# A change to a kernel

A Trainium2 kernel in Tile for eight cores. Each change is traced through the code before it is run; then its result is given, and at the end why.

## The inputs

From the reference program:

~~~python
D_MODEL = 1024
BATCH = 1
SEQ = 256
DEPTH = 2
N_A_LAYERS = DEPTH // 2
N_B_LAYERS = DEPTH - N_A_LAYERS
N_DENSE = (DEPTH + 1) // 2
N_MOE = DEPTH // 2
DN_HEADS = 8
DN_DK = 128
DN_DV = 128
DN_CONV = 4
DN_CHUNK = 64
SW_Q_HEADS = 16
SW_KV_HEADS = 4
SW_HEAD_DIM = 64
SW_WINDOW = 128
SW_BLOCK = 128
D_FF = 2816
N_EXPERTS = 8
TOP_K = 2
D_EXPERT = 2816
DEEP_ALPHA = (2 * DEPTH) ** 0.25
DEEP_BETA = (8 * DEPTH) ** -0.25
LN_EPS = 1e-5
RMS_EPS = 1e-6
kernel_name = "yoco_deltanet_swa_sink_alibi_moe_deepnorm"
_drawn_inputs = setup_float32
def setup_float32(seed: int = 0) -> dict:
    key = jax.random.key(0)
    ks = jax.random.split(key, 20)
    f32 = jnp.float32
    D = D_MODEL
    def nrm(k, shape, scale):
        return jax.random.normal(k, shape, f32) * scale
    dn_in_width = 2 * DN_HEADS * DN_DK + 2 * DN_HEADS * DN_DV + 2 * DN_HEADS
    dt = jnp.exp(jax.random.uniform(ks[3], (N_A_LAYERS, DN_HEADS), f32,
                                    math_log(1e-3), math_log(1e-1)))
    dt_bias = dt + jnp.log(-jnp.expm1(-dt))
    n_kv = SW_KV_HEADS * SW_HEAD_DIM
    w_k = nrm(ks[7], (D, n_kv), D ** -0.5)
    w_v = nrm(ks[8], (D, n_kv), D ** -0.5 * DEEP_BETA)
    return {
        "x": jax.random.normal(ks[0], (BATCH, SEQ, D), f32),
        "dn_w_in": nrm(ks[1], (N_A_LAYERS, D, dn_in_width), D ** -0.5),
        "dn_conv_w": nrm(ks[2], (N_A_LAYERS, DN_CONV, 2 * DN_HEADS * DN_DK + DN_HEADS * DN_DV), DN_CONV ** -0.5),
        "dn_a_log": jnp.log(jax.random.uniform(ks[4], (N_A_LAYERS, DN_HEADS), f32, 1.0, 16.0)),
        "dn_dt_bias": dt_bias,
        "dn_norm_w": 1.0 + nrm(ks[5], (N_A_LAYERS, DN_DV), 0.02),
        "dn_w_out": nrm(ks[6], (N_A_LAYERS, DN_HEADS * DN_DV, D), (DN_HEADS * DN_DV) ** -0.5 * DEEP_BETA),
        "w_kv_shared": jnp.concatenate([w_k, w_v], axis=1),
        "sw_w_q": nrm(ks[9], (N_B_LAYERS, D, SW_Q_HEADS * SW_HEAD_DIM), D ** -0.5),
        "sw_sinks": nrm(ks[10], (N_B_LAYERS, SW_Q_HEADS), 1.0),
        "sw_w_out": nrm(ks[11], (N_B_LAYERS, SW_Q_HEADS * SW_HEAD_DIM, D), (SW_Q_HEADS * SW_HEAD_DIM) ** -0.5 * DEEP_BETA),
        "ffn_w_gu": nrm(ks[12], (N_DENSE, D, 2 * D_FF), D ** -0.5),
        "ffn_w_down": nrm(ks[13], (N_DENSE, D_FF, D), D_FF ** -0.5 * DEEP_BETA),
        "moe_w_router": nrm(ks[14], (N_MOE, D, N_EXPERTS), D ** -0.5),
        "moe_w_gu": nrm(ks[15], (N_MOE, N_EXPERTS, D, 2 * D_EXPERT), D ** -0.5),
        "moe_w_down": nrm(ks[16], (N_MOE, N_EXPERTS, D_EXPERT, D), D_EXPERT ** -0.5 * DEEP_BETA),
        "ln_g": 1.0 + nrm(ks[17], (DEPTH, 2, D), 0.02),
        "ln_b": nrm(ks[18], (DEPTH, 2, D), 0.02),
    }
def setup_float32(seed=0):
    import zlib
    import numpy as np
    out = dict(_drawn_inputs(seed))
    spreads = {}
    factors = {'dn_norm_w': 8.0, 'sw_sinks': 4.658}
    for name, (base, spread) in spreads.items():
        noise = np.random.default_rng([zlib.crc32(name.encode()), seed]).standard_normal(out[name].shape)
        drawn = base * np.exp(spread * noise) if base else spread * noise
        out[name] = __import__('jax').numpy.asarray(drawn.astype(out[name].dtype))
    for name, factor in factors.items():
        out[name] = (out[name] * factor).astype(out[name].dtype)
    return out
def setup_inputs():
    return {k: jnp.asarray(v).astype(jnp.bfloat16) for k, v in setup_float32(0).items()}
~~~

## The kernel

This version passes the check below. Parts that the changes do not touch are left out, as marked.

~~~python
import math
import concourse.bass as bass
from concourse import mybir
BF = mybir.dt.bfloat16
F32 = mybir.dt.float32
AF = mybir.ActivationFunctionType
OP = mybir.AluOpType
AX = mybir.AxisListType
A8 = ("core_a", "core_b", "hbm")
G8 = [list(range(8))]
ALPHA = 4.0 ** 0.25
CAP = 96
NEG = -1.0e30
BUDGET = 720000
WIDE = 2000000
HEAT_AG = 30
HEAT_A2A = 12
def input_shard_spec():
    return {
        "dn_a_log": (None, A8),
        "dn_dt_bias": (None, A8),
        "sw_w_q": (None, None, A8),
        "sw_sinks": (None, A8),
        "ffn_w_down": (None, A8, None),
        "moe_w_gu": (None, A8, None, None),
        "moe_w_down": (None, A8, None, None),
    }
def dump(nc, name, ap):
    pass
def kernel(tc, ins, outs):
    nc = tc.nc
    pid = nc.partition_id()
    with tc.sbuf_pool(name="sb", bufs=1) as sb, tc.sbuf_pool(name="ov", bufs=1) as ov, tc.psum_pool(name="psum", bufs=7) as pp, tc.psum_pool(name="hot", bufs=1) as hp:
        build(tc, nc, pid, ins, outs, sb, ov, pp, hp)
def build(tc, nc, pid, ins, outs, sb, ov, pp, hotp):
    strict = [True]
    class Eng:
        def __init__(self, e):
            self.e = e
        def __getattr__(self, n):
            f = getattr(self.e, n)
            def call(*a, **k):
                r = f(*a, **k)
                if strict[0]:
                    tc.keep_in_program_order(r)
                return r
            return call
    V, S, T, P = Eng(nc.vector), Eng(nc.scalar), Eng(nc.tensor), Eng(nc.gpsimd)
    def ps(shape, dt=F32):
        return pp.tile(shape, dt, tag="ps", name="ps")
    def st(shape, dt, name):
        return sb.tile(shape, dt, name=name, tag=name)
    cur = [None, None]
    def open_phase(name):
        if cur[0] is not None:
            cur[0].__exit__(None, None, None)
        cur[0] = tc.sbuf_pool(name=name, bufs=1, reuse_waits="tile")
        cur[1] = cur[0].__enter__()
    def tt(shape, dt, name, bufs=1):
        return cur[1].tile(shape, dt, name=name, tag=name, bufs=bufs)
    open_phase("dn")
    def exchange(pairs, kind):
        with tc.collective(replica_groups=G8, shared_outs=[o for o, _ in pairs], sems=len(pairs)) as cc:
            incs = []
            for r, (o, i) in zip(cc.sems, pairs):
                if kind == "ag":
                    incs.append(cc.remote_dma_broadcast_einops(o, i, remote_sem=r, repeat="R p f -> S p R f"))
                else:
                    incs.append(cc.remote_dma_broadcast_einops(o, i, remote_sem=r, rearrange="R p S f -> S p R f"))
            for r, (o, _), inc in zip(cc.sems, pairs, incs):
                cc.wait_inc(r, inc, acquire=[o])
    def ot(shape, name, off):
        return ov.tile(shape, BF, name=name, tag=name, offset=off)
# ... lines 74 to 79 left out
    wq = st([128, 8, 128], BF, "wq")
    wkk = st([128, 8, 2, 64], BF, "wkk")
    wv = st([128, 8, 64], BF, "wv")
    wr = st([128, 8, 9], BF, "wr")
    rows = st([65, 128], BF, "rows")
    crow = st([4, 3, 128], BF, "crow")
    adt = st([128, 2], BF, "adt")
    snk = st([128, 2], BF, "snk")
    xA = [st([128, 8, 4, 32], BF, f"xA{h}") for h in range(2)]
    xB = [st([128, 8, 4, 32], BF, f"xB{h}") for h in range(2)]
    LNEXP, SILU = "natural_log_exp_and_others", "silu_and_others"
    S.preload_act_table_set(LNEXP)
    last = [None]
    def actv(*args, **kw):
        last[0] = S.activation(*args, **kw)
        return last[0]
    def order(b, a, sync=False):
        cls = mybir.DependencyClass.Sync if sync else mybir.DependencyClass.NoSync
        tc.add_manual_dep(b.ins, a.ins.name, mybir.DependencyInfo(cls, mybir.DependencyReason.DATA), reason="order")
    def preload(name):
        order(S.preload_act_table_set(name), last[0])
    dma = nc.sync.dma_start
    window = []
    budget = [WIDE]
    gate = [None]
    def bulk(out, in_):
        d = dma(out=out, in_=in_)
        n = 2
        for v in out.shape:
            n *= v
        j = len(window) - 1
        tot = n
        while j >= 0 and tot + window[j][1] <= budget[0]:
            tot += window[j][1]
            j -= 1
        if j >= 0:
            order(d, window[j][0], True)
        if gate[0] is not None:
            order(d, gate[0], True)
            gate[0] = None
        window.append((d, n))
    w_in = ins["dn_w_in"][0]
    sdma = nc.scalar.dma_start
    dma(out=x_tm[:, 0, :], in_=ins["x"][0][0:128, :])
    sdma(out=crow[:], in_=ins["dn_conv_w"][0].rearrange("w (c n) -> w c n", c=3)[:, :, bass.ds(pid * 128, 128)])
    dma(out=x_tm[:, 1, :], in_=ins["x"][0][128:256, :])
    sdma(out=adt[:, 0:1], in_=ins["dn_a_log"][0:1, :].to_broadcast([128, 1]))
    dma(out=wba[:], in_=w_in[:, 4096:4112].rearrange("(k p) c -> p k c", p=128))
    sdma(out=adt[:, 1:2], in_=ins["dn_dt_bias"][0:1, :].to_broadcast([128, 1]))
    for part in (1, 0, 2, 3):
        dma(out=w4[:, :, part, :], in_=w_in[:, bass.ds(pid * 128 + part * 1024, 128)].rearrange("(k p) c -> p k c", p=128))
    dma(out=rows[0:32, :], in_=ins["ln_g"].rearrange("l j (k p) -> (l j k) p", p=128))
    dma(out=rows[32:64, :], in_=ins["ln_b"].rearrange("l j (k p) -> (l j k) p", p=128))
    dma(out=rows[64:65, :], in_=ins["dn_norm_w"][0:1, :])
    for i in range(8):
# ... lines 135 to 147 left out
    bulk(wr[:, :, 0:8], ins["moe_w_router"][0].rearrange("(k p) c -> p k c", p=128))
    bulk(snk[:], ins["sw_sinks"][0:1, :].to_broadcast([128, 2]))
    wgc = []
    wuc = []
    gsrc = ins["moe_w_gu"][0, 0]
    dsrc = ins["moe_w_down"][0, 0]
    def load_gu(i, pool):
        for lst, base, nm in ((wgc, 0, "mg"), (wuc, 2816, "mu")):
            t = pool.tile([128, 8, 256], BF, name=f"{nm}{i}", tag=f"{nm}{i}")
            for h in range(4):
                bulk(t[:, 2 * h:2 * h + 2, :], gsrc[256 * h:256 * h + 256, base + i * 256:base + (i + 1) * 256].rearrange("(k p) c -> p k c", p=128))
            lst.append(t)
    ones = st([128, 128], BF, "ones")
    ones128 = tt([128, 128], BF, "ones128")
    onesn = st([128, 128], BF, "onesn")
    onesp = st([128, 128], BF, "onesp")
    identf = st([128, 128], F32, "identf")
    identa = st([128, 128], F32, "identa")
    ident = st([128, 128], BF, "ident")
    onesf = st([128, 128], F32, "onesf")
    ustr = st([128, 128], BF, "ustr")
# ... lines 169 to 175 left out
    hot = hotp.tile([128, 512], F32, name="hot", tag="hot")
    def heat(n):
        for _ in range(n):
            T.matmul(hot[:, 0:128], lhsT=ones[:], rhs=ones[:], start=True, stop=True)
    def aff(out, in_, pattern, base, cm, cmp, fill=0.0):
        P.affine_select(out=out, in_=in_, pattern=pattern, compare_op=cmp, fill=fill, base=base, channel_multiplier=cm)
    V.memset(ones[:], 1.0)
    P.memset(onesf[:], 1.0)
    aff(identf[:], onesf[:], [[-1, 128]], 0, 1, OP.is_equal)
    V.memset(zerof[:], 0.0)
    V.memset(one_c[:], 1.0)
# ... lines 187 to 191 left out
    V.memset(onesp[:], 1.0 / 1024)
    V.tensor_copy(ident[:], identf[:])
    mA = tt([128, 128], F32, "mA")
    mL = tt([128, 128], F32, "mL")
    mN = tt([128, 128], F32, "mN")
    mQ = tt([128, 128], F32, "mQ")
    def blk(t):
        return t[:].rearrange("p (j i) -> p j i", i=16)
    pad = tt([128, 3, 259], BF, "pad")
    aff(uincf[:], onesf[:], [[1, 128]], 0, -1, OP.is_ge)
    P.memset(pad[:, :, 0:3], 0.0)
    aff(mA[:], zerof[:], [[1, 128]], 0, -1, OP.is_gt, NEG)
    aff(blk(mA), blk(mA), [[-16, 8], [0, 16]], 0, 1, OP.is_ge, NEG)
    aff(mL[:], zerof[:], [[-1, 128]], 0, 1, OP.is_gt, -NEG)
    aff(blk(mL), blk(mL), [[16, 8], [0, 16]], 15, -1, OP.is_ge, -NEG)
    aff(blk(mN), blk(zerof), [[-16, 8], [0, 16]], -16, 1, OP.is_ge, -NEG)
    aff(mQ[:], zerof[:], [[1, 128]], 0, -1, OP.is_ge, NEG)
    heat(12)
    xT = tt([128, 8, 256], BF, "xT")
    cwc = tt([128, 12], F32, "cwc")
    for a in range(2):
        for h, cp in enumerate((V.tensor_copy, S.copy)):
            pt = ps([128, 4, 128], BF)
            for k in range(4):
                T.transpose(pt[:, k, :], x_tm[:, a, (4 * h + k) * 128:(4 * h + k + 1) * 128], ident[:])
            cp(xT[:, 4 * h:4 * h + 4, a * 128:(a + 1) * 128], pt[:])
        if a == 0:
            pc2 = ps([128, 12], BF)
            for c in range(3):
                T.transpose(pc2[:, 4 * c:4 * c + 4], crow[:, c, :], ident[0:4, 0:4])
            V.tensor_copy(cwc[:], pc2[:])
    cdiag = tt([128, 12, 128], BF, "cdiag")
    def conv_diag(part, eng):
        for i in range(part * 4, part * 4 + 4):
            if eng is S:
                S.mul(cdiag[:, i, :], ident[:], cwc[:, i:i + 1])
            else:
                eng.tensor_scalar(out=cdiag[:, i, :], in0=ident[:], scalar1=cwc[:, i:i + 1], scalar2=None, op0=OP.mult)
    wsel = tt([128, 8, 2], BF, "wsel")
    V.tensor_copy(wsel[:, :, 0:1], wba[:, :, bass.ds(pid, 1)])
    V.tensor_copy(wsel[:, :, 1:2], wba[:, :, bass.ds(pid + 8, 1)])
    conv_diag(0, P)
    conv_diag(2, P)
    P.tensor_scalar(out=identa[:], in0=identf[:], scalar1=ALPHA, scalar2=None, op0=OP.mult)
    aff(ustrf[:], onesf[:], [[1, 128]], 0, -1, OP.is_gt)
    P.tensor_copy(ustr[:], ustrf[:])
    slt = st([128, 16], F32, "slt")
    for h in range(16):
        P.memset(slt[:, h:h + 1], 2.0 ** (-8.0 * (h + 1) / 16))
    dist = st([128, 3, 128], F32, "dist")
    msk = st([128, 3, 128], F32, "msk")
    P.iota(dist[:], pattern=[[0, 3], [-1, 128]], base=0, channel_multiplier=1, allow_small_or_imprecise_dtypes=True)
    P.tensor_scalar(out=dist[:, 1, :], in0=dist[:, 1, :], scalar1=128.0, scalar2=None, op0=OP.add)
    P.memset(msk[:], 0.0)
    for b in (0, 2):
        aff(msk[:, b, :], msk[:, b, :], [[-1, 128]], 0, 1, OP.is_ge, -NEG)
    aff(msk[:, 1, :], msk[:, 1, :], [[1, 128]], 0, -1, OP.is_gt, -NEG)
    iot = st([128, 256], F32, "iot")
    P.iota(iot[:], pattern=[[1, 256]], base=1, channel_multiplier=0, allow_small_or_imprecise_dtypes=True)
    bap = ps([128, 2, 2])
    for a in range(2):
        for k in range(8):
            T.matmul(bap[:, a, :], lhsT=xT[:, k, a * 128:(a + 1) * 128], rhs=wsel[:, k, :], start=(k == 0), stop=(k == 7))
    adtf = tt([128, 2], F32, "adtf")
    ea = tt([128, 1], F32, "ea")
    nea = tt([128, 1], F32, "nea")
    vv = tt([128, 2, 2], F32, "vv")
    sa = tt([128, 2, 2], F32, "sa")
    sp = tt([128, 2, 2], F32, "sp")
    V.tensor_copy(adtf[:], adt[:])
    V.tensor_scalar(out=vv[:, :, 0:1], in0=bap[:, :, 0:1], scalar1=-1.0, scalar2=None, op0=OP.mult)
    V.tensor_scalar(out=vv[:, :, 1:2], in0=bap[:, :, 1:2], scalar1=adtf[:, 1:2], scalar2=None, op0=OP.add)
    V.scalar_tensor_tensor(out=sa[:], in0=vv[:], scalar=-1.0, in1=vv[:], op0=OP.mult, op1=OP.min)
    actv(ea[:], adtf[:, 0:1], AF.Exp)
    actv(sa[:], sa[:], AF.Exp)
    actv(sa[:], sa[:], AF.Ln, bias=one_c[:])
    V.tensor_scalar(out=nea[:], in0=ea[:], scalar1=-1.0, scalar2=None, op0=OP.mult)
    conv_diag(1, V)
    qkvT = tt([128, 3, 256], BF, "qkvT")
    hc = tt([128, 4, 256], F32, "hc")
    sg = tt([128, 4, 256], F32, "sg")
    def proj(part):
        pj = ps([128, 256])
        for k in range(8):
            T.matmul(pj[:], lhsT=w4[:, k, part, :], rhs=xT[:, k, :], start=(k == 0), stop=(k == 7))
        return pj
    def conv(part):
        cv = ps([128, 256])
        for i in range(4):
            T.matmul(cv[:], lhsT=cdiag[:, part * 4 + i, :], rhs=pad[:, part, i:i + 256], start=(i == 0), stop=(i == 3))
        return cv
    def clamp(part, src):
        V.tensor_scalar(out=hc[:, part, :], in0=src[:], scalar1=-80.0, scalar2=None, op0=OP.max)
    def sig_exp(part):
        actv(sg[:, part, :], hc[:, part, :], AF.Exp, scale=-1.0)
    def sig_ln(part):
        actv(sg[:, part, :], sg[:, part, :], AF.Ln, bias=one_c[:])
    def sig_fin(part):
        actv(sg[:, part, :], sg[:, part, :], AF.Exp, scale=-1.0)
    def silu_mul(part, out):
        P.tensor_tensor(out=out, in0=hc[:, part, :], in1=sg[:, part, :], op=OP.mult)
# ... lines 293 to 295 left out
    def l2sum(part):
        ss = ps([128, 256])
        T.matmul(ss[:], lhsT=(ones if part else ones128)[:], rhs=sq[:, part, :], start=True, stop=True)
        return ss
    def l2rs(part, ss):
        actv(rr[:, part, :], ss[:], AF.Ln, bias=(eps_rms if part else eps_q)[:])
        actv(rr[:, part, :], rr[:, part, :], AF.Exp, scale=-0.5)
    g = tt([128, 2], F32, "g")
    beta = tt([128, 2], F32, "beta")
# ... lines 305 to 309 left out
    V.tensor_copy(pad[:, 1, 3:259], pj[:])
    V.scalar_tensor_tensor(out=sp[:], in0=vv[:], scalar=0.0, in1=sa[:], op0=OP.max, op1=OP.add)
    V.tensor_scalar(out=g[:].unsqueeze(2), in0=sp[:, :, 1:2], scalar1=nea[:], scalar2=None, op0=OP.mult)
    actv(beta[:].unsqueeze(2), sp[:, :, 0:1], AF.Exp, scale=-1.0)
    preload(SILU)
    for a in range(2):
        V.tensor_scalar(out=gb[:, a, :], in0=onesf[:], scalar1=g[:, a:a + 1], scalar2=None, op0=OP.mult)
# ... lines 317 to 321 left out
    for a in range(2):
        V.tensor_scalar(out=bdg[:, a, :], in0=ident[:], scalar1=beta[:, a:a + 1], scalar2=None, op0=OP.mult)
    cv = conv(1)
    actv(qkvT[:, 1, :], cv[:], AF.Silu)
    preload(LNEXP)
    for a in range(2):
        T.matmul(gbp[:, a, :], lhsT=gb[:, a, :], rhs=uincf[:], start=True, stop=True)
    T.matmul(gbp[:, 2:4, :].rearrange("p a s -> p (a s)"), lhsT=ones[:], rhs=bdg[:].rearrange("p a s -> p (a s)"), start=True, stop=True)
    V.tensor_tensor(out=sq[:, 1, :], in0=qkvT[:, 1, :], in1=qkvT[:, 1, :], op=OP.mult)
    ss1 = l2sum(1)
    V.tensor_scalar(out=nbeta[:], in0=beta[:], scalar1=-1.0, scalar2=None, op0=OP.mult)
# ... lines 333 to 337 left out
    egr = tt([128, 128], F32, "egr")
    def expo(dst, m):
        for a in range(2):
            V.scalar_tensor_tensor(out=dst[:, a, :], in0=gbp[:, a, :], scalar=gc[:, a:a + 1], in1=m[:], op0=OP.subtract, op1=OP.add)
# ... lines 342 to 348 left out
    V.tensor_tensor(out=qkn[:, 1, :], in0=qkvT[:, 1, :], in1=rr[:, 1, :], op=OP.mult)
    V.scalar_tensor_tensor(out=fA[:], in0=eA[:], scalar=-1.0, in1=gbp[:, 2:4, :], op0=OP.mult, op1=OP.mult)
# ... lines 351 to 361 left out
    RN = []
    for a in range(2):
        p = tt([128, 2, 128], BF, f"pw{a}_0")
        V.tensor_tensor(out=p[:, 0, :], in0=gmk[a][:], in1=fA[:, a, :], op=OP.mult)
        V.scalar_tensor_tensor(out=p[:, 1, :], in0=gmk[a][:], scalar=nbeta[:, a:a + 1], in1=eL[:, a, :], op0=OP.mult, op1=OP.mult)
# ... lines 367 to 369 left out
        P.tensor_tensor(out=y[:], in0=p[:, 0, :], in1=ident[:], op=OP.add)
# ... lines 371 to 511 left out
        V.tensor_tensor(out=t[:], in0=gq[:, a, :], in1=eQ[:, a, :], op=OP.mult)
# ... lines 513 to 517 left out
    WT = tt([128, 128], BF, "WT")
# ... lines 519 to 525 left out
    V.tensor_tensor(out=v1[:], in0=uw[:, 0:128], in1=u1[:], op=OP.subtract)
# ... lines 527 to 539 left out
        V.scalar_tensor_tensor(out=oz[:, a, :], in0=oT[a][:], scalar=lnc[:, 64:65], in1=sg[:, 3, a * 128:(a + 1) * 128], op0=OP.mult, op1=OP.mult)
# ... lines 541 to 544 left out
        V.tensor_tensor(out=ogf[:, a * 128:(a + 1) * 128], in0=oz[:, a, :], in1=orr[:, a, :], op=OP.mult)
# ... lines 546 to 550 left out
    for j in range(2):
        V.scalar_tensor_tensor(out=bias[:, j, :], in0=dist[:].rearrange("p a s -> p (a s)"), scalar=slo[:, j:j + 1], in1=msk[:].rearrange("p a s -> p (a s)"), op0=OP.mult, op1=OP.add)
    snkf = st([128, 2], F32, "snkf")
    V.tensor_scalar(out=snkf[:], in0=snk[:], scalar1=-1.0, scalar2=None, op0=OP.mult)
# ... lines 555 to 561 left out
    def residual_psum(xr):
        rs = []
        for h in range(2):
            r = ps([128, 128])
            T.matmul(r[:], lhsT=identa[:], rhs=xr[:, 4 * h:4 * h + 4, :].rearrange("p k t -> p (k t)"), start=True, stop=False, skip_group_check=True)
            rs.append(r)
        return rs
    def out_proj(rs, w, o):
        for k in range(8):
            for h in range(8):
                T.matmul(rs[k // 4][:, (k % 4) * 32:(k % 4 + 1) * 32], lhsT=w[:, h, k * 128:(k + 1) * 128], rhs=o[:, h, :], start=False, stop=(h == 7), skip_group_check=True)
    def sum_parts(rs, fi):
        for h in range(2):
            for r in range(8):
                T.matmul(rs[h][:], lhsT=ident[:], rhs=fi[h][:, r, :], start=False, stop=(r == 7), skip_group_check=True)
    def layer_norm(rs, idx, name, need_f32=True):
        rb = tt([128, 2, 8, 32], BF, f"rb{name}")
        stp = [ps([128, 32]) for _ in range(2)]
        hs = [slice(0, 4), slice(4, 8)]
        r3 = [r[:].rearrange("p (k t) -> p k t", t=32) for r in rs]
        V.tensor_copy(rb[:, 0, hs[0], :], r3[0])
        actv(rb[:, 1, hs[0], :], r3[0], AF.Square)
        V.tensor_copy(rb[:, 0, hs[1], :], r3[1])
        V.tensor_tensor(out=rb[:, 1, hs[1], :], in0=rb[:, 0, hs[1], :], in1=rb[:, 0, hs[1], :], op=OP.mult)
# ... lines 586 to 588 left out
        for h in range(2):
            for k in range(8):
                T.matmul(rs[h][:].rearrange("p (k t) -> p k t", t=32), lhsT=onesn[:], rhs=rb[:, 0, k, :].unsqueeze(1).to_broadcast([128, 4, 32]), start=False, stop=(k == 7), skip_group_check=True)
        va = tt([128, 32], F32, f"va{name}")
        actv(va[:], stp[0][:], AF.Square)
        V.tensor_tensor(out=va[:], in0=stp[1][:], in1=va[:], op=OP.subtract)
        rs_ = tt([128, 32], F32, f"rs{name}")
        actv(rs_[:], va[:], AF.Ln, bias=eps_ln[:])
        actv(rs_[:], rs_[:], AF.Exp, scale=-0.5)
        rc = tt([128, 8, 32], F32, f"rc{name}")
        rn = tt([128, 8, 32], F32, f"rn{name}")
        yb = [st([128, 4, 32], BF, f"yb{name}{h}") for h in range(2)]
        def col(o, h):
            return lnc[:, o + idx * 8 + 4 * h:o + idx * 8 + 4 * h + 4].unsqueeze(2).to_broadcast([128, 4, 32])
        for h in range(2):
            V.tensor_tensor(out=rc[:, hs[h], :], in0=r3[h], in1=col(0, h), op=OP.mult)
        for h in range(2):
            V.tensor_tensor(out=rn[:, hs[h], :], in0=rc[:, hs[h], :], in1=rs_[:].unsqueeze(1).to_broadcast([128, 4, 32]), op=OP.mult)
        for h in range(2):
            V.tensor_tensor(out=yb[h][:], in0=rn[:, hs[h], :], in1=col(32, h), op=OP.add)
        y = None
        if need_f32:
            y = st([128, 8, 32], F32, f"y{name}")
            for h in range(2):
                V.tensor_tensor(out=y[:, hs[h], :], in0=rn[:, hs[h], :], in1=col(32, h), op=OP.add)
        return y, yb
    def gather_x(xa, yb):
        exchange([(xa[h][:].rearrange("p r k t -> p r (k t)"), yb[h][:].rearrange("p k t -> p (k t)")) for h in range(2)], "ag")
    def xk(xa, k):
        return xa[k // 4][:, :, k % 4, :]
    r1 = residual_psum(xres)
    out_proj(r1, wo1, oga)
    x1, x1b = layer_norm(r1, 0, "a")
    preload(SILU)
    cur[0].__exit__(None, None, None)
    cur[0] = None
    late_cm = tc.sbuf_pool(name="late", bufs=1, reuse_waits="tile")
    late = late_cm.__enter__()
    wo2 = late.tile([128, 8, 1024], BF, name="wo2", tag="wo2")
    for i in range(8):
        for h in range(2):
            bulk(wo2[:, i, 512 * h:512 * h + 512], ins["sw_w_out"][0][128 * i:128 * i + 128, 512 * h:512 * h + 512])
    for i in range(4, 11):
        load_gu(i, sb if i < 8 else late)
    open_phase("mid")
    gather_x(xA, x1b)
    heat(HEAT_AG)
    act = tt([128, 3, 256], BF, "act")
    fs = ((0, 128), (128, 128), (256, 96))
    for i, (f0, fn) in enumerate(fs):
        gu = ps([128, 2, 256])
        for kh in range(2):
            for j in range(2):
                for k in range(4 * kh, 4 * kh + 4):
                    T.matmul(gu[0:fn, j, :], lhsT=fgu[:, k, j * 352 + f0:j * 352 + f0 + fn], rhs=xk(xA, k), start=(k == 0 and j == 0), stop=(k == 7), skip_group_check=True)
        sg_ = tt([128, 256], F32, f"sg{i}")
        actv(sg_[0:fn, :], gu[0:fn, 0, :], AF.Silu)
        V.tensor_tensor(out=act[0:fn, i, :], in0=sg_[0:fn, :], in1=gu[0:fn, 1, :], op=OP.mult)
    preload(LNEXP)
    fo = [tt([128, 8, 4, 32], BF, f"fo{h}") for h in range(2)]
    hps = [ps([128, 2, 256]) for _ in range(4)]
    def down(kp, i):
        f0, fn = fs[i]
        for kk in range(2):
            k = kp * 2 + kk
            T.matmul(hps[kp][:, kk, :], lhsT=fdn[0:fn, i, k * 128:(k + 1) * 128], rhs=act[0:fn, i, :], start=(i == 0 and kk == 0), stop=(i == 2), skip_group_check=True)
    for i in range(2):
        for kp in range(4):
            down(kp, i)
    for kp in range(4):
        down(kp, 2)
        cp = V.tensor_copy if kp % 2 else S.copy
        cp(fo[kp // 2][:, :, (kp % 2) * 2:(kp % 2) * 2 + 2, :].rearrange("p s k t -> p k s t"), hps[kp][:].rearrange("p k (s t) -> p k s t", t=32))
    fi = [t[:].rearrange("p r k t -> p r (k t)") for t in xB]
    exchange([(fi[h], fo[h][:].rearrange("p s k t -> p s (k t)")) for h in range(2)], "a2a")
    r2 = residual_psum(x1)
    heat(HEAT_A2A)
    sum_parts(r2, fi)
    x2, x2b = layer_norm(r2, 1, "b")
    open_phase("att")
    gather_x(xB, x2b)
    heat(HEAT_AG)
    qT = tt([128, 256], BF, "qT")
    kT = tt([128, 256], BF, "kT")
# ... lines 673 to 677 left out
    for kh in range(2):
        ks = range(4 * kh, 4 * kh + 4)
        for k in ks:
            T.matmul(pq[:], lhsT=wq[:, k, :], rhs=xk(xB, k), start=(k == 0), stop=(k == 7))
        for k in ks:
            T.matmul(pk[:], lhsT=wkk[:, k, :, :].rearrange("p a c -> p (a c)"), rhs=xk(xB, k), start=(k == 0), stop=(k == 7))
    S.mul(qT[:], pq[:], -0.125)
    V.tensor_copy(kT[:], pk[:])
    def vproj(ks):
        for k in ks:
            T.matmul(pv[:], lhsT=wv[:, k, :], rhs=xk(xB, k), start=(k == 0), stop=(k == 7))
    vproj(range(0, 5))
    halves = (slice(0, 128), slice(128, 384))
    prs = (slice(0, 64), slice(64, 128))
    scs = []
    for j in range(2):
# ... lines 694 to 696 left out
        T.matmul(sc[:, 128:384], lhsT=qT[pr, 128:256], rhs=kT[pr, 0:256], start=True, stop=True)
        scs.append(sc)
    vproj(range(5, 8))
    S.copy(vT[:], pv[:])
    pvt = ps([128, 2, 64], BF)
    for a in range(2):
        T.transpose(pvt[:, a, :], vT[:, a * 128:(a + 1) * 128], ident[0:64, 0:64])
    sbias = [tt([128, 386], F32, f"sbias{j}") for j in range(2)]
    pbs = [tt([128, 386], BF, f"pbf{j}") for j in range(2)]
# ... lines 706 to 717 left out
    for j in range(2):
        for b, cs in enumerate(halves):
            V.tensor_tensor_reduce(out=sbias[j][:, keys[b]], in0=scs[j][:, cs], in1=bias[:, j, cs], scale=1.0, scalar=snkf[:, j:j + 1], op0=OP.add, op1=OP.min, accum_out=mx[:, j, b:b + 1])
            actv(pbs[j][:, wide[b]], sbias[j][:, wide[b]], AF.Exp, scale=-1.0, bias=mx[:, j, b:b + 1], accum_out=den[:, j, b:b + 1])
    V.tensor_copy(vt[:], pvt[:])
    for j in range(2):
        pT = ps([128, 3, 128], BF)
        for b, c in enumerate((0, 129, 257)):
            T.transpose(pT[:, b, :], pbs[j][:, c:c + 128], ident[:])
        V.reciprocal(den[:, j, :], den[:, j, :])
        V.tensor_tensor(out=rdb[:, j, :, :], in0=ones[:].rearrange("p (b c) -> p b c", b=2), in1=den[:, j, :].unsqueeze(2).to_broadcast([128, 2, 64]), op=OP.mult)
        (S.copy if j else V.tensor_copy)(pTs[j][:], pT[:])
    rdp = ps([128, 256])
    for j in range(2):
        for b in range(2):
            T.matmul(rdp[prs[j], b * 128:(b + 1) * 128], lhsT=rdb[:, j, b, :], rhs=ident[:], start=True, stop=True)
    S.copy(rds[:], rdp[:])
    op_ = ps([128, 256])
    for j in range(2):
        pr = prs[j]
        T.matmul(op_[pr, 0:128], lhsT=vt[:, 0, :], rhs=pTs[j][:, 0, :], start=True, stop=True)
        T.matmul(op_[pr, 128:256], lhsT=vt[:, 0, :], rhs=pTs[j][:, 1, :], start=True, stop=False)
        T.matmul(op_[pr, 128:256], lhsT=vt[:, 1, :], rhs=pTs[j][:, 2, :], start=False, stop=True)
    V.tensor_tensor(out=obf, in0=op_[:], in1=rds[:], op=OP.mult)
    oba = st([128, 8, 32], BF, "oba")
    exchange([(oba[:], ob[:])], "a2a")
    r3 = residual_psum(x2)
    out_proj(r3, wo2, oba)
    x3, x3b = layer_norm(r3, 2, "c")
    wdc = [ot([128, 2, 1024], f"md{i}", 4096 * i) for i in range(11)]
    md_todo = [(h, i, j) for h in range(2) for i in range(11) for j in range(2)]
    def load_md(n):
        for h, i, j in md_todo[:n]:
            bulk(wdc[i][:, j, 512 * h:512 * h + 512], dsrc[i * 256 + j * 128:i * 256 + j * 128 + 128, 512 * h:512 * h + 512])
        del md_todo[:n]
    load_md(8)
    open_phase("moe")
    gather_x(xA, x3b)
    heat(HEAT_AG)
    lg = ps([128, 2, 9])
    xtm = tt([128, 2, 1024], BF, "xtm")
    def logits(kh):
        for k in range(4 * kh, 4 * kh + 4):
            for a in range(2):
                for r in range(4):
                    gate[0] = T.matmul(lg[32 * r:32 * r + 32, a, :], lhsT=xA[kh][:, 4 * a + r, k % 4, :], rhs=wr[:, k, :], start=(k == 0 and a == 0), stop=(k == 7), skip_group_check=True)
    def tok_major(a, h):
        pt = ps([128, 4, 128], BF)
        for k in range(4):
            for r in range(4):
                T.transpose(pt[32 * r:32 * r + 32, k, :], xA[h][:, 4 * a + r, k, :], ident[:])
        return pt
    def tok_evac(a, h, pt, cp):
        cp(xtm[:, a, 512 * h:512 * h + 512], pt[:].rearrange("p k t -> p (k t)"))
    logits(0)
    logits(1)
    budget[0] = WIDE
    load_md(36)
    p00 = tok_major(0, 0)
    tok_evac(0, 0, p00, S.copy)
    p01 = tok_major(0, 1)
    p10 = tok_major(1, 0)
    tok_evac(1, 0, p10, S.copy)
    p11 = tok_major(1, 1)
    m8 = tt([128, 2, 8], F32, "m8")
    lgs = tt([128, 2, 9], F32, "lgs")
    V.tensor_copy(lgs[:], lg[:])
    for a in range(2):
        V.max(out=m8[:, a, :], in_=lgs[:, a, 0:8])
    mask = tt([128, 2], BF, "mask")
    V.tensor_tensor(out=mask[:].unsqueeze(2), in0=lgs[:, :, 8:9], in1=m8[:, :, 1:2], op=OP.is_ge)
    tok_evac(0, 1, p01, V.tensor_copy)
    pos = ps([128, 2])
    T.matmul(pos[:, 0:2], lhsT=ustr[:], rhs=mask[:], start=True, stop=False, skip_group_check=True)
    T.matmul(pos[:, 1:2], lhsT=ones[:], rhs=mask[:, 0:1], start=False, stop=True, skip_group_check=True)
    posm = tt([128, 2], F32, "posm")
    V.scalar_tensor_tensor(out=posm[:], in0=pos[:], scalar=1.0, in1=mask[:], op0=OP.add, op1=OP.mult)
    tok_evac(1, 1, p11, S.copy)
    gt = tt([128, 2], F32, "gt")
    dd = tt([128, 2, 2], F32, "dd")
    def gates():
        V.tensor_tensor(out=dd[:, :, 0:1], in0=m8[:, :, 1:2], in1=m8[:, :, 0:1], op=OP.subtract)
        V.tensor_tensor(out=dd[:, :, 1:2], in0=lgs[:, :, 8:9], in1=m8[:, :, 0:1], op=OP.subtract)
        actv(dd[:], dd[:], AF.Exp)
        preload(SILU)
        V.tensor_scalar(out=gt[:].unsqueeze(2), in0=dd[:, :, 0:1], scalar1=1.0, scalar2=None, op0=OP.add)
        V.reciprocal(gt[:], gt[:])
        V.tensor_tensor(out=gt[:].unsqueeze(2), in0=gt[:].unsqueeze(2), in1=dd[:, :, 1:2], op=OP.mult)
    mo = [tt([128, 8, 4, 32], BF, f"mo{h}") for h in range(2)]
    C = CAP
    Pm = tt([128, 2, C], BF, "Pm")
    Pg = tt([128, 2, C], BF, "Pg")
    PgT = tt([C, 256], BF, "PgT")
    xg = tt([128, 8, C], BF, "xg")
    ac = tt([128, 22, C], BF, "ac")
    for a in range(2):
        V.tensor_scalar(out=Pm[:, a, :], in0=iot[:, 0:C], scalar1=posm[:, a:a + 1], scalar2=None, op0=OP.is_equal)
    for h in range(2):
        xp = ps([128, 4, C])
        for kk in range(4):
            k = h * 4 + kk
            for a in range(2):
                T.matmul(xp[:, kk, :], lhsT=xtm[:, a, k * 128:(k + 1) * 128], rhs=Pm[:, a, :], start=(a == 0), stop=(a == 1))
        (S.copy if h else V.tensor_copy)(xg[:, h * 4:h * 4 + 4, :], xp[:])
    heat(8)
    gates()
    for a in range(2):
        V.tensor_scalar(out=Pg[:, a, :], in0=iot[:, 0:C], scalar1=posm[:, a:a + 1], scalar2=gt[:, a:a + 1], op0=OP.is_equal, op1=OP.mult)
    def gate_up(f):
        i, o = f // 2, (f % 2) * 128
        gu = ps([128, 2, C])
        for j, w in enumerate((wgc[i], wuc[i])):
            for k in range(8):
                T.matmul(gu[:, j, :], lhsT=w[:, k, o:o + 128], rhs=xg[:, k, :], start=(k == 0), stop=(k == 7))
        sg_ = tt([128, C], F32, "msg", 3)
        actv(sg_[:], gu[:, 0, :], AF.Silu)
        V.tensor_tensor(out=ac[:, f, :], in0=sg_[:], in1=gu[:, 1, :], op=OP.mult)
    for f in range(22):
        gate_up(f)
        if f == 3:
            pgt = ps([C, 256], BF)
            for a in range(2):
                T.transpose(pgt[:, a * 128:(a + 1) * 128], Pg[:, a, :], ident[:])
            V.tensor_copy(PgT[:], pgt[:])
    preload(LNEXP)
    ysb = tt([C, 1024], BF, "ysb")
    cps_ = (S.copy, V.tensor_copy)
    def moe_down(m):
        yt = ps([128, C])
        for f in range(22):
            T.matmul(yt[:], lhsT=wdc[f // 2][:, f % 2, m * 128:(m + 1) * 128], rhs=ac[:, f, :], start=(f == 0), stop=(f == 21))
        y = tt([128, C], BF, "yts", 3)
        cps_[m % 2](y[:], yt[:])
        return y
    def turn(m, y):
        tr = ps([C, 128], BF)
        T.transpose(tr[:], y[:], ident[:])
        cps_[m % 2](ysb[:, m * 128:(m + 1) * 128], tr[:])
    def combine(q):
        hp = ps([128, 2, 256])
        for kk in range(2):
            k = 2 * q + kk
            T.matmul(hp[:, kk, :], lhsT=ysb[:, k * 128:(k + 1) * 128], rhs=PgT[:], start=True, stop=True)
        o = (q % 2) * 2
        cps_[q % 2](mo[q // 2][:, :, o:o + 2, :].rearrange("p s k t -> p k s t"), hp[:].rearrange("p k (s t) -> p k s t", t=32))
    yts = []
    for m in range(8):
        yts.append(moe_down(m))
        if m >= 1:
            turn(m - 1, yts[m - 1])
        if m >= 3 and m % 2:
            combine((m - 3) // 2)
    turn(7, yts[7])
    combine(3)
    mi = fi
    exchange([(mi[h], mo[h][:].rearrange("p s k t -> p s (k t)")) for h in range(2)], "a2a")
    r4 = residual_psum(x3)
    heat(HEAT_A2A)
    sum_parts(r4, mi)
    _, x4b = layer_norm(r4, 3, "d", need_f32=False)
    fin = [tt([32, 512], BF, f"fin{h}") for h in range(2)]
    for h in range(2):
        ft = ps([32, 4, 128], BF)
        for k in range(4):
            T.transpose(ft[:, k, :], x4b[h][:, k, :], ident[:])
        (V.tensor_copy if h else S.copy)(fin[h][:], ft[:].rearrange("p k t -> p (k t)"))
    fall = [ot([32, 8, 512], f"fall{h}", 8192 * h) for h in range(2)]
    exchange([(fall[h][:], fin[h][:]) for h in range(2)], "ag")
    for h in range(2):
        dma(out=outs[0][0].rearrange("(r p) d -> p r d", p=32)[:, :, 512 * h:512 * h + 512], in_=fall[h][:])
    cur[0].__exit__(None, None, None)
    late_cm.__exit__(None, None, None)
~~~

## The check

Each version is built for the chip and then run in the instruction-level simulator with its race detector on. The run must end, and the outputs must be finite and agree with the reference within bounds. A version can fail by a data race, a semaphore race, a deadlock, NaN or inf, wrong values, a read of memory that it has not written, or a refusal by the build. The simulator fills memory that was never written with NaN and refuses most reads of bytes that still belong to an earlier tile. Tile gives a tile its slot at its first write; tiles of one tag take their slots in the order in which the code first writes them, while other ready work may be reordered; a deadlock over slots is found when the kernel is built.

## Change 1, to the kernel above

~~~diff
--- before.py
+++ after.py
@@ -9,7 +9,6 @@
 A8 = ("core_a", "core_b", "hbm")
 G8 = [list(range(8))]
 ALPHA = 4.0 ** 0.25
-CAP = 96
 NEG = -1.0e30
 BUDGET = 720000
 WIDE = 2000000
@@ -104,6 +103,7 @@
     gate = [None]
     def bulk(out, in_):
         d = dma(out=out, in_=in_)
+        tc.keep_in_program_order(d)
         n = 2
         for v in out.shape:
             n *= v
@@ -246,7 +246,7 @@
     for b in (0, 2):
         aff(msk[:, b, :], msk[:, b, :], [[-1, 128]], 0, 1, OP.is_ge, -NEG)
     aff(msk[:, 1, :], msk[:, 1, :], [[1, 128]], 0, -1, OP.is_gt, -NEG)
-    iot = st([128, 256], F32, "iot")
+    iot = st([128, 256], BF, "iot")
     P.iota(iot[:], pattern=[[1, 256]], base=1, channel_multiplier=0, allow_small_or_imprecise_dtypes=True)
     bap = ps([128, 2, 2])
     for a in range(2):
@@ -624,7 +624,9 @@
     cur[0] = None
     late_cm = tc.sbuf_pool(name="late", bufs=1, reuse_waits="tile")
     late = late_cm.__enter__()
-    wo2 = late.tile([128, 8, 1024], BF, name="wo2", tag="wo2")
+    ov2_cm = tc.sbuf_pool(name="ov2", bufs=1)
+    ov2 = ov2_cm.__enter__()
+    wo2 = ov2.tile([128, 8, 1024], BF, name="wo2", tag="wo2", offset=0)
     for i in range(8):
         for h in range(2):
             bulk(wo2[:, i, 512 * h:512 * h + 512], ins["sw_w_out"][0][128 * i:128 * i + 128, 512 * h:512 * h + 512])
@@ -787,11 +789,15 @@
     mask = tt([128, 2], BF, "mask")
     V.tensor_tensor(out=mask[:].unsqueeze(2), in0=lgs[:, :, 8:9], in1=m8[:, :, 1:2], op=OP.is_ge)
     tok_evac(0, 1, p01, V.tensor_copy)
-    pos = ps([128, 2])
+    pos = ps([128, 3])
     T.matmul(pos[:, 0:2], lhsT=ustr[:], rhs=mask[:], start=True, stop=False, skip_group_check=True)
+    for a in range(2):
+        T.matmul(pos[:, 2:3], lhsT=ones[:], rhs=mask[:, a:a + 1], start=False, stop=(a == 1), skip_group_check=True)
     T.matmul(pos[:, 1:2], lhsT=ones[:], rhs=mask[:, 0:1], start=False, stop=True, skip_group_check=True)
     posm = tt([128, 2], F32, "posm")
-    V.scalar_tensor_tensor(out=posm[:], in0=pos[:], scalar=1.0, in1=mask[:], op0=OP.add, op1=OP.mult)
+    ext = tt([1, 3], mybir.dt.int32, "ext")
+    extf = tt([1, 2], F32, "extf")
+    V.scalar_tensor_tensor(out=posm[:], in0=pos[:, 0:2], scalar=1.0, in1=mask[:], op0=OP.add, op1=OP.mult)
     tok_evac(1, 1, p11, S.copy)
     gt = tt([128, 2], F32, "gt")
     dd = tt([128, 2, 2], F32, "dd")
@@ -804,71 +810,115 @@
         V.reciprocal(gt[:], gt[:])
         V.tensor_tensor(out=gt[:].unsqueeze(2), in0=gt[:].unsqueeze(2), in1=dd[:, :, 1:2], op=OP.mult)
     mo = [tt([128, 8, 4, 32], BF, f"mo{h}") for h in range(2)]
-    C = CAP
-    Pm = tt([128, 2, C], BF, "Pm")
-    Pg = tt([128, 2, C], BF, "Pg")
-    PgT = tt([C, 256], BF, "PgT")
-    xg = tt([128, 8, C], BF, "xg")
-    ac = tt([128, 22, C], BF, "ac")
-    for a in range(2):
-        V.tensor_scalar(out=Pm[:, a, :], in0=iot[:, 0:C], scalar1=posm[:, a:a + 1], scalar2=None, op0=OP.is_equal)
+    Pm = tt([128, 2, 256], BF, "Pm")
+    Pg = tt([128, 2, 256], BF, "Pg")
+    PgT = tt([128, 2, 256], BF, "PgT")
+    ac = ov2.tile([128, 22, 256], BF, name="ac", tag="ac", offset=0)
+    xg = ov2.tile([128, 8, 256], BF, name="xg", tag="xg", offset=11264)
+    ysb = tt([128, 2, 1024], BF, "ysb")
+    sgs = [tt([128, 256], F32, f"msg{i}") for i in range(2)]
+    yts = [tt([128, 256], BF, f"yts{i}") for i in range(3)]
+    for t in sgs + yts:
+        P.memset(t[:], 0.0)
+    P.memset(ysb[:, 1, :], 0.0)
+    cps_ = (S.copy, V.tensor_copy)
+    V.tensor_scalar(out=ext[:, 0:1], in0=pos[0:1, 2:3], scalar1=1.0, scalar2=None, op0=OP.max)
+    for a in range(2):
+        V.tensor_scalar(out=Pm[:, a, :], in0=iot[:], scalar1=posm[:, a:a + 1], scalar2=None, op0=OP.is_equal)
+    for i, w in ((1, 127.0), (2, 255.0)):
+        V.tensor_scalar(out=extf[:, i - 1:i], in0=pos[0:1, 2:3], scalar1=128.0, scalar2=w, op0=OP.is_gt, op1=OP.mult)
+    V.tensor_scalar(out=ext[:, 1:3], in0=extf[:], scalar1=1.0, scalar2=None, op0=OP.add)
+    xps = [ps([128, 4, 128]) for _ in range(2)]
     for h in range(2):
-        xp = ps([128, 4, C])
         for kk in range(4):
             k = h * 4 + kk
             for a in range(2):
-                T.matmul(xp[:, kk, :], lhsT=xtm[:, a, k * 128:(k + 1) * 128], rhs=Pm[:, a, :], start=(a == 0), stop=(a == 1))
-        (S.copy if h else V.tensor_copy)(xg[:, h * 4:h * 4 + 4, :], xp[:])
-    heat(8)
+                T.matmul(xps[h][:, kk, :], lhsT=xtm[:, a, k * 128:(k + 1) * 128], rhs=Pm[:, a, 0:128], start=(a == 0), stop=(a == 1))
+        cps_[1 - h](xg[:, h * 4:h * 4 + 4, 0:128], xps[h][:])
+    ET = mybir.EngineType
+    shapes = {}
+    for e, et in ((T, ET.PE), (S, ET.Activation), (V, ET.DVE)):
+        loads, (n_, m2, m3) = nc.values_load_multi_w_load_instructions(ext[0:1, :], engines=(et,), min_val=1, max_val=256, skip_runtime_bounds_check_because="a count of 256 tokens, at least 1")
+        for ld in loads:
+            tc.keep_in_program_order(ld)
+        want = [[(1, n_)], [(1, m2)]]
+        if e is T:
+            want.append([(1, m3)])
+        else:
+            want += [[(1, m2), (128, 4)], [(1, m2), (256, 4)]]
+        regs = [e.e.shape_register(i) for i in range(len(want))]
+        e.move_shape(regs, want)
+        shapes[e] = regs
+    def cut(e, i, ap):
+        return ap.shape_from_register(shapes[e][i])
+    def copy_cut(e, i, out, in_, o=None):
+        out, in_ = cut(e, i if o is None else o, out), cut(e, i, in_)
+        if e is S:
+            S.activation(out, in_, AF.Copy)
+        else:
+            V.tensor_copy(out, in_)
+    gus = [ps([128, 2, 256]) for _ in range(3)]
+    for t in gus:
+        T.matmul(t[:].rearrange("p a c -> p (a c)"), lhsT=ones[:], rhs=ones[:].unsqueeze(1).to_broadcast([128, 4, 128]), start=True, stop=True)
+    xqs = [ps([128, 4, 128]) for _ in range(2)]
+    for h in range(2):
+        for kk in range(4):
+            k = h * 4 + kk
+            for a in range(2):
+                T.matmul(cut(T, 1, xqs[h][:, kk, :]), lhsT=xtm[:, a, k * 128:(k + 1) * 128], rhs=cut(T, 1, Pm[:, a, 128:256]), start=(a == 0), stop=(a == 1))
+        copy_cut((V, S)[h], 2, xg[:, h * 4:h * 4 + 4, 128:256], xqs[h][:], 3)
     gates()
     for a in range(2):
-        V.tensor_scalar(out=Pg[:, a, :], in0=iot[:, 0:C], scalar1=posm[:, a:a + 1], scalar2=gt[:, a:a + 1], op0=OP.is_equal, op1=OP.mult)
+        V.tensor_scalar(out=Pg[:, a, :], in0=iot[:], scalar1=posm[:, a:a + 1], scalar2=gt[:, a:a + 1], op0=OP.is_equal, op1=OP.mult)
     def gate_up(f):
         i, o = f // 2, (f % 2) * 128
-        gu = ps([128, 2, C])
+        gu = gus[f % 3]
         for j, w in enumerate((wgc[i], wuc[i])):
             for k in range(8):
-                T.matmul(gu[:, j, :], lhsT=w[:, k, o:o + 128], rhs=xg[:, k, :], start=(k == 0), stop=(k == 7))
-        sg_ = tt([128, C], F32, "msg", 3)
-        actv(sg_[:], gu[:, 0, :], AF.Silu)
+                T.matmul(cut(T, 0, gu[:, j, :]), lhsT=w[:, k, o:o + 128], rhs=cut(T, 0, xg[:, k, :]), start=(k == 0), stop=(k == 7))
+        sg_ = sgs[f % 2]
+        actv(cut(S, 0, sg_[:]), cut(S, 0, gu[:, 0, :]), AF.Silu)
         V.tensor_tensor(out=ac[:, f, :], in0=sg_[:], in1=gu[:, 1, :], op=OP.mult)
+    def moe_down(m):
+        yt = ps([128, 256])
+        for f in range(22):
+            T.matmul(cut(T, 0, yt[:]), lhsT=wdc[f // 2][:, f % 2, m * 128:(m + 1) * 128], rhs=cut(T, 0, ac[:, f, :]), start=(f == 0), stop=(f == 21))
+        copy_cut((S, V)[m % 2], 0, yts[m % 3][:], yt[:])
+    def turn(m):
+        y = yts[m % 3]
+        c = slice(m * 128, (m + 1) * 128)
+        tr = ps([128, 128], BF)
+        T.transpose(tr[:], y[:, 0:128], ident[:])
+        cps_[m % 2](ysb[:, 0, c], tr[:])
+        tr2 = ps([128, 128], BF)
+        T.matmul(cut(T, 1, tr2[:]), lhsT=y[:, 128:256], rhs=cut(T, 1, ident[:]), start=True, stop=True, is_transpose=True)
+        copy_cut((S, V)[m % 2], 1, ysb[:, 1, c], tr2[:])
+    def combine(ks):
+        hp = ps([128, len(ks), 256])
+        for kk, k in enumerate(ks):
+            T.matmul(hp[:, kk, :], lhsT=ysb[:, 0, k * 128:(k + 1) * 128], rhs=PgT[:, 0, :], start=True, stop=False)
+            T.matmul(cut(T, 2, hp[:, kk, :]), lhsT=ysb[:, 1, k * 128:(k + 1) * 128], rhs=cut(T, 2, PgT[:, 1, :]), start=False, stop=True)
+        q, o = ks[0] // 4, ks[0] % 4
+        dst = mo[q][:, :, o:o + len(ks), :].rearrange("p s k t -> p k s t")
+        cps_[ks[0] // 2 % 2](dst, hp[:].rearrange("p k (s t) -> p k s t", t=32))
     for f in range(22):
         gate_up(f)
         if f == 3:
-            pgt = ps([C, 256], BF)
-            for a in range(2):
-                T.transpose(pgt[:, a * 128:(a + 1) * 128], Pg[:, a, :], ident[:])
+            pgt = ps([128, 2, 256], BF)
+            for h in range(2):
+                for a in range(2):
+                    T.transpose(pgt[:, h, a * 128:(a + 1) * 128], Pg[:, a, h * 128:(h + 1) * 128], ident[:])
             V.tensor_copy(PgT[:], pgt[:])
     preload(LNEXP)
-    ysb = tt([C, 1024], BF, "ysb")
-    cps_ = (S.copy, V.tensor_copy)
-    def moe_down(m):
-        yt = ps([128, C])
-        for f in range(22):
-            T.matmul(yt[:], lhsT=wdc[f // 2][:, f % 2, m * 128:(m + 1) * 128], rhs=ac[:, f, :], start=(f == 0), stop=(f == 21))
-        y = tt([128, C], BF, "yts", 3)
-        cps_[m % 2](y[:], yt[:])
-        return y
-    def turn(m, y):
-        tr = ps([C, 128], BF)
-        T.transpose(tr[:], y[:], ident[:])
-        cps_[m % 2](ysb[:, m * 128:(m + 1) * 128], tr[:])
-    def combine(q):
-        hp = ps([128, 2, 256])
-        for kk in range(2):
-            k = 2 * q + kk
-            T.matmul(hp[:, kk, :], lhsT=ysb[:, k * 128:(k + 1) * 128], rhs=PgT[:], start=True, stop=True)
-        o = (q % 2) * 2
-        cps_[q % 2](mo[q // 2][:, :, o:o + 2, :].rearrange("p s k t -> p k s t"), hp[:].rearrange("p k (s t) -> p k s t", t=32))
-    yts = []
+    groups = {3: (0, 1), 4: (2, 3), 6: (4, 5), 7: (6,)}
     for m in range(8):
-        yts.append(moe_down(m))
+        moe_down(m)
         if m >= 1:
-            turn(m - 1, yts[m - 1])
-        if m >= 3 and m % 2:
-            combine((m - 3) // 2)
-    turn(7, yts[7])
-    combine(3)
+            turn(m - 1)
+        if m in groups:
+            combine(groups[m])
+    turn(7)
+    combine((7,))
     mi = fi
     exchange([(mi[h], mo[h][:].rearrange("p s k t -> p s (k t)")) for h in range(2)], "a2a")
     r4 = residual_psum(x3)
@@ -886,4 +936,5 @@
     for h in range(2):
         dma(out=outs[0][0].rearrange("(r p) d -> p r d", p=32)[:, :, 512 * h:512 * h + 512], in_=fall[h][:])
     cur[0].__exit__(None, None, None)
+    ov2_cm.__exit__(None, None, None)
     late_cm.__exit__(None, None, None)
~~~

### Trace

1. Hunks in order.
 - `CAP` goes.
 - `bulk` pins each load in program order.
 - `iot` becomes bf16.
 - `wo2` moves to a new pool `ov2` at offset 0.
 - `pos` gains a third column for the total count; `ext` (int32) and `extf` are new.
 - The expert body is rewritten for 256 slots, with `ac` and `xg` in `ov2`, fixed tiles `sgs`, `yts`, `ysb`, `gus`, shape registers on three engines, and `combine` groups.
 - `ov2` is closed before `late`.

2. `CAP` and `C`: every printed use lies in the replaced block, and no printed line still reads either name.

3. `tc.keep_in_program_order(d)` in `bulk`: could a load pinned early wait for something that needs a later load? The manual edges point to earlier window entries. The one forward-looking wait is `gate[0]`, the last `logits` matmul, which needs `wr` and `xA`; `wr` was loaded far earlier. `load_md(8)` runs before the gate is set, `load_md(36)` after it, and 8 + 36 = 44 = 2·11·2. The `wo2` load waits for the closed "dn" phase, whose work needs only earlier loads. All edges follow the text, so there is no cycle.

4. `iot` holds 1..256. bf16 keeps integers to 256 exactly, and `posm` is at most 256, so `is_equal` stays exact. Both printed readers are `V.tensor_scalar` with fp32 pointer scalars.

5. `ov2`: `wo2` takes 8·1024·2 = 16384 bytes. `ac` is 22·256·2 = 11264 at 0; `xg` is 8·256·2 = 4096 at 11264, ending at 15360. They do not overlap each other, only `wo2`. Last read of `wo2` is `out_proj(r3, wo2, oba)`; the first `xg` write depends on `xtm`, gathered from `x3b`, computed from `r3`. Data flow already puts that write after the read, besides the slot release.

6. Space. Old phase tiles: 384+384+512+1536+4224+2048+1152+576 = 10816. New: 1024 (`Pm`) + 1024 (`Pg`) + 1024 (`PgT`) + 4096 (`ysb`) + 2048 (`sgs`) + 1536 (`yts`) = 10752, plus two tiny tiles. `iot` gives back 512 and `wo2` only moves. There is no growth. The pools close in nesting order: phase, `ov2`, `late`.

7. `pos`: the first matmul with `start=True` writes columns 0:2 and clears the bank's bits. Column 2 then gets `a=0` with its bit clear (overwrite) and `a=1` with it set (add): the total. Column 1 has its bit set from the first matmul and receives the block-0 count. The Trainium skill's PSUM page states just this: a later group without `first_mm`, on disjoint columns, overwrites where the bit is clear. All 128 partitions hold the total, so `pos[0:1, 2:3]` is right.

8. Count arithmetic. For 60: n=60, m2=0·127+1=1, m3=1. For 128: `is_gt` is false, giving 1 and 1. For 129: 128 and 256. For 0: n=1 through `max`. All lie in 1..256. `ext` is int32 and all three elements are written before `values_load...` reads them; the data dependency covers that. Each engine reads its own copy, and the loads and `move_shape` are pinned before the uses.

9. Shape descriptors: entries are (step, count), innermost first. Index 2 `(1,m2),(128,4)` matches `xqs[h][:]`; index 3 `(1,m2),(256,4)` matches `xg[..., 128:256]`, whose row is 256. `copy_cut(..., 2, xg..., xqs..., 3)` gives 3 to the output and 2 to the input. T's index 2 is m3, used only in `combine`, on unit-step rows.

10. PSUM slots, seven of tag "ps". After `pos`: `xps` 2, `gus` 3, `xqs` 2, seven in all, and `xps` is evacuated without needing later ones. Before them `lg`, `p00..p11` and `pos` each have their evacuation in the text before `xps` is written. At f=3, `gus` hold three and `pgt` takes a free slot. `moe_down`, `turn` and `combine` use short-lived tiles. Each of these is one bank: 2·256·4 = 2048, 4·128·4 = 2048. No slot cycle.

11. Unwritten data in gate/up? `V.tensor_tensor(out=ac[:, f, :], in0=sg_[:], in1=gu[:, 1, :])` reads all 256 columns, while matmul and Silu wrote n. `sgs` were zeroed by `P.memset`; `gus` were filled over 512 columns with 128.0 by the ones matmul. The `start=True` matmuls later clear bits over the bank, but only bits: the skill's PSUM page says unwritten bytes keep their old data and are readable by VectorE. So the tail is 0·128 = 0. Trip f=0 uses `gus[0]`, `sgs[0]`; f=10 `gus[1]`, `sgs[0]`; f=21 `gus[0]`, `sgs[1]`; tails never change.

12. `xg` past slot 128: for n ≤ 128 only column 128 is written, and `cut(T, 0, xg[:, k, :])` reads columns below 128. For n > 128 all 128 are copied. The `xqs` read has the m2 columns just written.

13. Down: `yt` is written on n columns and read on n. `yts[m % 3]` tails are zero from the memset. `turn` reads both halves, all written. In `tr2`, the moving identity is cut to m2 columns and the stationary is `y[:, 128:256]`. With m2=1, the transpose zeroes the half-word after its element, as the skill warns, inside `tr2`'s own unread bytes. `copy_cut` moves one column, a value y[0,128+t]=0, into zeroed `ysb[:, 1, :]`. With 128 the full block is transposed.

14. `combine`: m=3 handles (0,1), turned through 2; m=4 (2,3) after `turn(3)`; m=6 (4,5) after `turn(5)`; m=7 (6) after `turn(6)`; finally (7). Destinations: 6 gives q=1, o=2; 7 gives o=3. In `hp`, both matmuls of kk=0 end before the `start=True` of kk=1. With m3=1 the extra term is `ysb` zeros times `PgT[:,1,0]`=0. `PgT[:, h, a*128..]` is the transpose of `Pg[:, a, h*128..]`, as needed.

15. Hazards between engines: S reads `gu[:, 0]` and V reads `gu[:, 1]` of one bank, a pair the per-bank tracking orders. The rewrite of `gus[f % 3]` three trips later waits for both readers by tile dependency. `yts[m % 3]` is rewritten after `turn(m-3)` read it. S's Copy calls bypass `actv`, so `last[0]` still names the last Silu or Exp, and program order holds the table loads around them. `layer_norm` is partly left out, but no change enters it.

16. Operands: no GpSimd operand is in PSUM (`P.memset` targets are SBUF); V has one PSUM tensor input per instruction; bf16 PSUM is written by transposes only. The capacity rise from 96 to 256 drops no token.

17. Weighing: no fault was found. The riskiest access is the full-width read of `gu[:, 1, :]` past n, closed by the ones matmul over `gus` together with `P.memset` of `sgs`. Remaining doubt lies in the builder's handling of shape-register patterns, on which the Trainium skill says little. The forecast is a pass.

Verdict before the run: it passes the check (chance of passing: 77 in 100).

### Result

The version passed the check.

## Why change 1 passed

A near version read memory that it had not written, or went out of bounds:

~~~text
concourse.bass_interp.WorkerFailure: Worker process crashed during simulation: 1 (exit code 1), 2 (exit code 1), 3 (exit code 1), 4 (exit code 1), 5 (exit code 1), 6 (exit code 1), 7 (exit code 1), 8 (exit code 1)
Worker 1 raised RuntimeError: Attempt to read data for psum tensor ps_1827 (id: 96) accessed memory that's potentially conflicting with
- ps_1003 (line 49, id: 61)
(The other workers' errors are in this exception's `raised`, and on stderr.)
~~~

From that version to this one:

~~~diff
--- before.py
+++ after.py
@@ -858,4 +858,7 @@
         else:
             V.tensor_copy(out, in_)
+    gus = [ps([128, 2, 256]) for _ in range(3)]
+    for t in gus:
+        T.matmul(t[:].rearrange("p a c -> p (a c)"), lhsT=ones[:], rhs=ones[:].unsqueeze(1).to_broadcast([128, 4, 128]), start=True, stop=True)
     xqs = [ps([128, 4, 128]) for _ in range(2)]
     for h in range(2):
@@ -870,5 +873,5 @@
     def gate_up(f):
         i, o = f // 2, (f % 2) * 128
-        gu = ps([128, 2, 256])
+        gu = gus[f % 3]
         for j, w in enumerate((wgc[i], wuc[i])):
             for k in range(8):
~~~

The weakest place is `V.tensor_tensor(out=ac[:, f, :], in0=sg_[:], in1=gu[:, 1, :], op=OP.mult)`. It reads all 256 columns of the up half, while `T.matmul(cut(T, 0, gu[:, j, :]), ...)` writes only as many as the token count. Two things keep the read legal: `gus` is three tiles held for all 22 trips, and the ones matmul `rhs=ones[:].unsqueeze(1).to_broadcast([128, 4, 128])` writes all 512 columns of each before the first cut matmul. The tail of the product is then 0 from `P.memset(t[:], 0.0)` on `sgs` times 128.

The near version took `gu = ps([128, 2, 256])` on every trip. Its tile got a bank whose tail was never rewritten, so those bytes still belonged to an earlier tile. The message says this: a read for `ps_1827` met memory of `ps_1003`. The message gives no instruction, but the code leaves one candidate: in the rewritten body only the read of `gu[:, 1, :]` is wider than what its matmuls wrote, and the differing lines change only how `gu` gets its tile and what fills it. The rule that a read of another tile's bytes is refused comes from the check and the message. The PSUM page adds that a later `start=True` clears bits, not data, so the 128.0 stays.

On a chip. No chip run of this version is shown, and a pass in the simulator leaves that open.

The trace in hindsight. Step 11 decided it: it asked who writes the columns past the count and closed the question with the ones matmul and the memset. The near version's error bears this out. Recounted: 128 rows of ones give 128.0; 4·128 = 512 columns fill one 2048-byte bank; f=10 uses `gus[1]`, `sgs[0]`, and f=21 uses `gus[0]`, `sgs[1]`. Step 6's sums, 10816 and 10752, hold, as does the load count 44. Step 10's seven banks hold. The pass settles step 17's doubt about the builder's handling of shape registers, and it agrees with step 3's finding that the pinned loads form no cycle. Step 15 rested on partly left-out `layer_norm` being untouched.

To carry over. When a matmul's output is cut to a runtime count but a later instruction reads the full tile, check that the same PSUM tile was written in full earlier and, if it was filled only once before the trips, that it is held across them, not drawn afresh from the pool.
